# A change to a kernel

A Trainium2 kernel in raw Bass. Each change is traced through the code before it is run; then its result is given, and at the end why.

## The inputs

From the reference program:

~~~python
D_MODEL = 1024
BATCH = 1
SEQ = 1024
DEPTH = 1
DEC_BATCH = 1
DEC_SEQ = 256
PAST_LEN = 128
D_MIX = D_MODEL
D_CONV = D_MIX // 2
D_FOURIER = D_MIX - D_CONV
CONV_HEADS = 8
FOURIER_GROUPS = 8
FOURIER_GROUP_DIM = D_FOURIER // FOURIER_GROUPS
CONV_WIDTH = 3
CONV_PAD = (CONV_WIDTH - 1) // 2
D_IN = 3 * D_CONV + D_FOURIER
N_EXPERTS = 16
CAPACITY_FACTOR = 2
D_FF = 2816
EPS = 1e-6
kernel_name = "hybrid_conv_fourier_ec_encoder"
_drawn_inputs = setup_inputs
def setup_inputs(seed: int = 0) -> dict:
    key = jax.random.key(seed)
    ks = jax.random.split(key, 16)
    f32 = jnp.float32
    nrm = lambda k, shape, scale: jax.random.normal(k, shape, f32) * scale
    gain = lambda k, shape: 1.0 + 0.02 * jax.random.normal(k, shape, f32)
    return {
        "x_prompt": jax.random.normal(ks[0], (BATCH, SEQ, D_MODEL), f32),
        "x_sample": jax.random.normal(ks[1], (DEC_BATCH, DEC_SEQ, D_MODEL), f32),
        "norm_mix": gain(ks[2], (DEPTH, D_MODEL)),
        "w_in": nrm(ks[3], (DEPTH, D_MODEL, D_IN), D_MODEL ** -0.5),
        "conv_w": nrm(ks[4], (DEPTH, CONV_WIDTH, D_CONV), CONV_WIDTH ** -0.5),
        "g_conv": gain(ks[5], (DEPTH, D_CONV)),
        "g_fourier": gain(ks[6], (DEPTH, D_FOURIER)),
        "w_out": nrm(ks[7], (DEPTH, D_MIX, D_MODEL), D_MIX ** -0.5),
        "norm_ffn": gain(ks[8], (DEPTH, D_MODEL)),
        "w_router": nrm(ks[9], (DEPTH, D_MODEL, N_EXPERTS), D_MODEL ** -0.5),
        "w_gate": nrm(ks[10], (DEPTH, N_EXPERTS, D_MODEL, D_FF), D_MODEL ** -0.5),
        "w_up": nrm(ks[11], (DEPTH, N_EXPERTS, D_MODEL, D_FF), D_MODEL ** -0.5),
        "w_down": nrm(ks[12], (DEPTH, N_EXPERTS, D_FF, D_MODEL), D_FF ** -0.5),
        "norm_final": gain(ks[13], (D_MODEL,)),
    }
def setup_inputs(seed=0):
    import zlib
    import numpy as np
    out = dict(_drawn_inputs(seed))
    spreads = {}
    factors = {'g_conv': 4.461, 'g_fourier': 4.509, 'norm_ffn': 5.091, 'norm_final': 2.739}
    for name, (base, spread) in spreads.items():
        noise = np.random.default_rng([zlib.crc32(name.encode()), seed]).standard_normal(out[name].shape)
        drawn = base * np.exp(spread * noise) if base else spread * noise
        out[name] = __import__('jax').numpy.asarray(drawn.astype(out[name].dtype))
    for name, factor in factors.items():
        out[name] = (out[name] * factor).astype(out[name].dtype)
    return out
~~~

## The kernel

This version passes the check below. Parts that the changes do not touch are left out, as marked.

~~~python
from contextlib import ExitStack
import concourse.bass as bass
import numpy as np
from concourse import mybir
F32 = mybir.dt.float32
F32R = mybir.dt.float32r
U32 = mybir.dt.uint32
ALU = mybir.AluOpType
ACT = mybir.ActivationFunctionType
AX_X = mybir.AxisListType.X
P = 128
D = 1024
SEQ, DEC = 1024, 256
T = SEQ + DEC
TILES = T // P
DH = D // 2
GROUP = 64
KD = D // P
JH = DH // P
E = 16
F = 2816
FB = F // P
NC = FB // 2
CAP, CAPS = 2 * SEQ // E, 2 * DEC // E
C = CAP + CAPS
UNITS = 3 * NC
UNIT = 2 * D
RAW = 11
SPL = 3
EPS = 1e-6
HE = SEQ // 4 + 2
HO = SEQ // 4
SE = DEC // 4 + 2
SO = DEC // 4
LARGE = 2 * HE + 2 * HO
SMALL = 2 * SE + 2 * SO
HB = SEQ // 2 // P
AB_T = T
def build(nc, x, norm_mix, w_in, conv_w, g_conv, g_fourier, w_out, norm_ffn, w_router, w_gate, w_up, w_down,
          norm_final, dft_d, dft_s, out):
    acc = nc.dram_tensor("acc_dram", (T, D), F32).ap()
    xn_d = nc.dram_tensor("xn_dram", (T, D), F32).ap()
    x_t = x.rearrange("(t p) d -> t p d", p=P)
# ... lines 44 to 48 left out
    wout_v = w_out[0].rearrange("(k p) d -> k p d", p=P)
# ... lines 50 to 52 left out
    with ExitStack() as ctx:
        base = 16512
        def at(name, offset, shape, dt=F32):
            return nc.alloc_sbuf_tensor_at(name, shape, dt, offset=base + offset)
        def sem(name):
            return ctx.enter_context(nc.semaphore(name))
        KB = 1024
        hT_h = at("hT_h", 0, [P, KD, T], F32R)
        hT_l = at("hT_l", 40 * KB, [P, KD, T], F32R)
        Y_h = at("Y_h", 0, [P, JH, TILES, 2 * P], F32R)
        Y_l = at("Y_l", 40 * KB, [P, JH, TILES, 2 * P], F32R)
        yconv = at("yconv", 80 * KB, [P, JH, T])
        AB_h = at("AB_h", 100 * KB, [P, JH, T], F32R)
        AB_l = at("AB_l", 120 * KB, [P, JH, T], F32R)
        yfour = at("yfour", 120 * KB, [P, JH, T])
        xt = at("xt", 80 * KB, [P, TILES, D])
# ... lines 69 to 74 left out
        VW = T + 4
# ... lines 76 to 84 left out
        tsm = at("tsm", 100 * KB, [P, 2, SMALL], F32R)
        qf = at("qf", 103 * KB, [P, T])
        sqf = at("sqf", 108 * KB, [P, T])
        qcp = at("qcp", 113 * KB, [P, HE + HO + SE + SO])
        wo_raw = at("wo_raw", 116 * KB, [P, 2, DH])
        wof_h = at("wof_h", 0, [P, JH, D], F32R)
        wof_l = at("wof_l", 40 * KB, [P, JH, D], F32R)
        ysh = at("ysh", 16 * KB, [P, 2, KD, P], F32R)
        ysl = at("ysl", 24 * KB, [P, 2, KD, P], F32R)
# ... lines 94 to 99 left out
        AH = 64 + E
        A = at("A", 80 * KB, [AH, SEQ // 2])
# ... lines 102 to 111 left out
        GB = 2 * C
# ... lines 113 to 133 left out
        gm2 = at("gm2", M1 + 544, [P, KD])
        cw = at("cw", M1 + 576, [P, 3, JH])
        ones = at("ones", M1 + 640, [P, 2])
        eps = at("eps", M1 + 1312, [P, 1])
        rt2 = at("rt2", M1 + 1344, [P, 2])
# ... lines 139 to 153 left out
        ps = ctx.enter_context(nc.psum_tensor("ps", [P, 8, 512], F32))
        psf = ps[:, :, :].rearrange("p b n -> p (b n)")
        def bank(b, n=1):
            return psf[:, b * 512:(b + n) * 512]
        const_in = sem("const_in")
        gffn_in = sem("gffn_in")
        dd_in = sem("dd_in")
        tab_in = sem("tab_in")
        ident_ok = sem("ident_ok")
        x_in = [sem(f"x_in{t}") for t in range(TILES)]
        x_sq = sem("x_sq")
        x_rt = sem("x_rt")
        x_r = sem("x_r")
        xs_ok = sem("xs_ok")
        xT_ps = sem("xT_ps")
        hTh_ok = sem("hTh_ok")
        hTl_ok = sem("hTl_ok")
# ... lines 171 to 191 left out
        Yl_ok = sem("Yl_ok")
        ds_done = sem("ds_done")
        qcp_ok = sem("qcp_ok")
        yf_ok = sem("yf_ok")
        qf_ok = sem("qf_ok")
        qfs_ok = sem("qfs_ok")
        wo_in = [sem(f"wo_in{s}") for s in range(2)]
        woh_ok = sem("woh_ok")
        wol_ok = sem("wol_ok")
        r_in = [sem(f"r_in{s}") for s in range(2)]
        ysh_ok = sem("ysh_ok")
        ysl_ok = sem("ysl_ok")
        oc_done = sem("oc_done")
        of_done = sem("of_done")
# ... lines 206 to 247 left out
        lone = sem("lone")
# ... lines 249 to 256 left out
        last_out = [sem(f"last_out{s}") for s in range(2)]
        def three(eng, o, a_h, a_l, b_h, b_l, first, last):
            eng.matmul(o, a_h, b_h, start=first, stop=False, skip_group_check=True)
            eng.matmul(o, a_h, b_l, start=False, stop=False, skip_group_check=True)
            return eng.matmul(o, a_l, b_h, start=False, stop=last, skip_group_check=True)
        def final_tiles(i):
            return [t for t in range(TILES) if 2 * NC + 3 + min(t, TILES - 2) == i]
        block = ctx.enter_context(nc.Block())
        @block.sync
        def _(sp):
            sp.dma_start(gmix[:, :], norm_mix[0].rearrange("(k p) -> p k", p=P), allow_slow_non_contiguous=True).then_inc(const_in, 16)
            sp.dma_start(gm2[:, 0:JH], g_conv[0].rearrange("(k p) -> p k", p=P), allow_slow_non_contiguous=True).then_inc(const_in, 16)
            sp.dma_start(gm2[:, JH:KD], g_fourier[0].rearrange("(k p) -> p k", p=P), allow_slow_non_contiguous=True).then_inc(const_in, 16)
            for i in range(3):
                sp.dma_start(cw[:, i, :], conv_w[0, i].rearrange("(k p) -> p k", p=P), allow_slow_non_contiguous=True).then_inc(const_in, 16)
            for t in range(TILES):
                sp.dma_start(xt[:, t, :], x_t[t]).then_inc(x_in[t], 16)
            with sp.Fori(0, 2) as jj:
                for q in range(6):
# ... lines 276 to 279 left out
            for j in range(JH):
                sp.wait_ge(winl_ok, 12 + j + 1)
                sp.dma_start(win_raw[:, j % 2, :, :],
                             win_v[:, :, 3 * DH + P * j:3 * DH + P * (j + 1)]).then_inc(win_in[j % 2], 16)
            for n in range(2 * KD):
                if n < 2:
                    sp.wait_ge(dd_done, TILES)
                else:
                    sp.wait_ge(wol_ok, n - 1)
                sp.dma_start(wo_raw[:, n % 2, :], wout_v[n // 2][:, (n % 2) * DH:(n % 2 + 1) * DH]).then_inc(wo_in[n % 2], 16)
            sp.wait_ge(ds_done, 3 * JH)
            sp.dma_start(gffn[:, :], norm_ffn.partition_broadcast(P)[:, 0, :]).then_inc(gffn_in, 16)
            sp.dma_start(wr[:, :, :], w_router[0].rearrange("(k p) e -> p k e", p=P)).then_inc(gffn_in, 16)
            for s in range(2):
                sp.dma_start(xr[:, s, :], x_t[s]).then_inc(r_in[s], 16)
            with sp.Fori(0, TILES // 2 - 1) as tb:
                for s in range(2):
# ... lines 297 to 333 left out
        def _(pool):
# ... lines 335 to 359 left out
            sv_ = dft_s.rearrange("h p n -> p h n")
            pool.dma_start(tab_h[:, :, :].rearrange("p b n -> p (b n)"), sv_[:, 0, 0:HB * LARGE]).then_inc(tab_in, 16)
            pool.dma_start(tab_l[:, :, :].rearrange("p b n -> p (b n)"), sv_[:, 1, 0:HB * LARGE]).then_inc(tab_in, 16)
            pool.wait_ge(dd_done, TILES)
            pool.dma_start(tsm[:, :, :], sv_[:, :, HB * LARGE:]).then_inc(tab_in, 16)
            pool.memset(qf[:, :], 0.0).then_inc(qfs_ok, 1)
            pool.wait_ge(qfs_ok, 1)
            for j in range(JH):
                pool.wait_ge(yf_ok, 8 * (j + 1))
                pool.tensor_tensor(sqf[:, :], yfour[:, j, :], yfour[:, j, :], ALU.mult).then_inc(qfs_ok, 1)
                pool.wait_ge(qfs_ok, 2 * j + 2)
                pool.tensor_tensor(qf[:, :], qf[:, :], sqf[:, :], ALU.add).then_inc(qfs_ok, 1)
                pool.wait_ge(qfs_ok, 2 * j + 3)
            pool.sem_inc(qf_ok, 1)
            def gather(e, prior):
                if prior is not None:
                    pool.wait_ge(xg_ps, prior)
                pool.tensor_copy(gidx[:, 0:1], idxT[:, bass.ds(e, 1)]).then_inc(gi_ok, 1)
                pool.tensor_copy(gidx[:, 1:2], idxT[:, bass.ds(e + 32, 1)]).then_inc(gi_ok, 1)
                pool.wait_ge(gi_ok, e * 2 + 2)
                pool.sem_inc(lone, 1)
                pool.indirect_dma_start(xg[:, :], None, xn_d,
                                        bass.IndirectOffsetOnAxis(gidx[:, 0:1], 0)).then_inc(xg_in[0], 16)
                pool.indirect_dma_start(xgs[:, :], None, xn_d,
                                        bass.IndirectOffsetOnAxis(gidx[0:CAPS, 1:2], 0)).then_inc(xg_in[1], 16)
            def slots(e, first=False):
                if not first:
                    pool.wait_ge(added[0], e * 16)
                    pool.wait_ge(added[1], e * 16)
                pool.tensor_copy(sidx[:, 0:1], idxT[:, bass.ds(e, 1)]).then_inc(cg_ok, 1)
                pool.tensor_copy(sidx[:, 1:2], idxT[:, bass.ds(e + 32, 1)]).then_inc(cg_ok, 1)
                pool.tensor_copy(cgate[:, 0:1], gateT[:, bass.ds(e, 1)]).then_inc(cg_ok, 1)
                pool.tensor_copy(cgate[:, 1:2], gateT[:, bass.ds(e + 32, 1)]).then_inc(cg_ok, 1)
                pool.wait_ge(cg_ok, e * 4 + 4)
# ... lines 394 to 423 left out
            pool.wait_ge(fo_ok, TILES + 1)
            pool.indirect_dma_start(out, bass.IndirectOffsetOnAxis(sidx[:, 0:1], 0), yP[:, :], None).then_inc(last_out[0], 16)
            pool.wait_ge(fo_ok, TILES + 2)
            pool.indirect_dma_start(out, bass.IndirectOffsetOnAxis(sidx[0:CAPS, 1:2], 0), yS2[:, :], None).then_inc(last_out[1], 16)
            for s in range(2):
                pool.wait_ge(last_out[s], 16)
        @block.scalar
        def _(act):
            act.wait_ge(ident_ok, 4)
            def square_x(t):
                s = t % 2
                act.wait_ge(x_in[t], 16)
                if t >= 2:
                    act.wait_ge(xs_ok, t - 1)
                act.activation(sqj[:, :], xt[:, t, :], ACT.Square, accum_out=ss[:, s:s + 1]).then_inc(x_sq, 1)
                act.wait_ge(x_sq, t + 1)
                act.activation(rm[:, 0, s:s + 1], ss[:, s:s + 1], ACT.Sqrt, bias=eps[:, 0:1], scale=1.0 / D).then_inc(x_rt, 1)
            square_x(0)
            square_x(1)
            for t in range(TILES):
                if t + 2 < TILES:
                    square_x(t + 2)
                act.wait_ge(xT_ps, t + 1)
                act.activation(hT_h[:, :, t * P:(t + 1) * P],
                               bank(2 * (t % 2), 2).rearrange("p (k t) -> p k t", k=KD), ACT.Copy).then_inc(hTh_ok, 1)
            act.wait_ge(const_in, 96)
            def win_hi(n, slot, landed):
                act.wait_ge(win_in[slot], landed)
                act.wait_ge(u_done, n + 1)
                for k in range(KD):
                    last = act.activation(win_h[:, slot, k, :], win_raw[:, slot, k, :], ACT.Copy, scale=gmix[:, k:k + 1])
                last.then_inc(winh_ok, 1)
            win_hi(0, 0, 16)
            with act.Fori(0, 2) as jj:
                for q in range(6):
                    n, j = jj * 6 + q, jj * 2 + q // 3
                    win_hi(n + 1, (q + 1) % 2, jj * 48 + 16 * ((q + 1) // 2 + 1))
                    if q % 3 == 0:
                        act.wait_ge(u_done, n + 3)
                        act.wait_ge(v_ok, j + 1)
                        act.activation(uc[:, :], bank(3 * (q % 2), 3)[:, 0:T], ACT.Copy).then_inc(uc_ok, 1)
                    if q % 3 == 1:
                        act.wait_ge(v_ok, j + 2)
                        act.wait_ge(y_ok, j + 1)
                        act.activation(tc[:, :], v[:, 0:T + 2], ACT.Copy, scale=cw[:, 0, bass.ds(j, 1)]).then_inc(t_ok, 1)
            for j in range(JH):
# ... lines 470 to 478 left out
                act.activation(uc[:, 0:SEQ // 2], u[:, SEQ // 2:SEQ], ACT.Copy).then_inc(tmp_ok, 1)
                act.activation(uc[:, SEQ // 2:SEQ // 2 + DEC // 2], u[:, SEQ + DEC // 2:T], ACT.Copy).then_inc(tmp_ok, 1)
                act.wait_ge(ab_ok, 4 * (j + 1))
                act.activation(AB_h[:, j, :], tc[:, 0:T], ACT.Copy).then_inc(abh_ok, 1)
            act.wait_ge(nrm_ps, 1)
            act.activation(rm[:, 0, :], bank(7)[:, 0:TILES], ACT.Sqrt, bias=eps[:, 0:1], scale=1.0 / DH).then_inc(rn_rt, 1)
            act.wait_ge(abl_ok, JH)
            for t in range(TILES):
                act.wait_ge(dd_done, t + 1)
                act.activation(Y_h[:, :, t, :], bank(2 * (t % 2), 2).rearrange("p (j c) -> p j c", j=JH),
                               ACT.Copy).then_inc(Yh_ok, 1)
            def wo_hi(n):
                k, h = n // 2, n % 2
                act.wait_ge(wo_in[n % 2], 16 * (n // 2 + 1))
                dst = woc_h if k < JH else wof_h
                act.activation(dst[:, k % JH, h * DH:(h + 1) * DH], wo_raw[:, n % 2, :], ACT.Copy,
                               scale=gm2[:, k:k + 1]).then_inc(woh_ok, 1)
            act.wait_ge(u_done, 2 + 16)
            act.wait_ge(nrm_ps, 1)
            for j in range(JH):
                for i, (b, o, w) in enumerate(((5, 0, HE), (7, HE, HO))):
                    act.wait_ge(ds_done, 3 * j + i + 1)
                    if j:
                        act.wait_ge(yf_ok, 8 * (j - 1) + 2 * (i + 1))
                    act.activation(qcp[:, o:o + w], bank(b)[:, 0:w], ACT.Copy).then_inc(qcp_ok, 1)
                    wo_hi(4 * j + 2 * i)
                    wo_hi(4 * j + 2 * i + 1)
                act.wait_ge(ds_done, 3 * j + 3)
                if j:
                    act.wait_ge(yf_ok, 8 * j)
                act.activation(qcp[:, HE + HO:HE + HO + SE], bank(3)[:, SE:2 * SE], ACT.Copy).then_inc(qcp_ok, 1)
                act.activation(qcp[:, HE + HO + SE:], bank(3)[:, 2 * SE + SO:SMALL], ACT.Copy).then_inc(qcp_ok, 1)
            def stage_hi(t, s):
                act.wait_ge(of_done, t + 1)
                if isinstance(t, int) and t == 0:
                    act.wait_ge(ds_done, 3 * JH)
                for h, y in enumerate((yconv, yfour)):
                    act.activation(ysh[:, s, JH * h:JH * (h + 1), :], y[:, :, bass.ds(t * P, P)], ACT.Copy).then_inc(ysh_ok, 1)
            def rows(t, s, before, after):
                if after:
                    stage_hi(t + 1, 1 - s)
                if before:
                    act.wait_ge(nT_ps, t + 2)
                    act.wait_ge(lg_ps, t)
                    act.activation(xnT[:, :, :], bank(4, 2).rearrange("p (k t) -> p k t", k=KD), ACT.Copy).then_inc(nT_ok, 1)
                if before != "end":
                    act.wait_ge(x2_ok, t + 2)
                    act.activation(sq2[:, :], xr[:, s, :], ACT.Square, accum_out=ss[:, 2 + s:3 + s]).then_inc(ss_ok, 1)
                    act.wait_ge(ss_ok, t + 1)
                    act.activation(rt2[:, s:s + 1], ss[:, 2 + s:3 + s], ACT.Sqrt, bias=eps[:, 0:1], scale=1.0 / D).then_inc(rt_ok, 1)
            act.wait_ge(yf_ok, 8 * JH)
            stage_hi(0, 0)
            act.wait_ge(nrm_ps, 2)
            act.activation(rm[:, 1, :], bank(7)[:, 16:16 + TILES], ACT.Sqrt, bias=eps[:, 0:1], scale=1.0 / DH).then_inc(rn_rt, 1)
            rows(0, 0, False, True)
            with act.Fori(0, TILES // 2 - 1) as tb:
# ... lines 535 to 545 left out
            def split_hi(e, i):
                act.wait_ge(raw_in[i % RAW], e * (16 * UNITS // RAW) + 16 * (i // RAW + 1))
                if isinstance(e, int) and e == 0 and i < SPL:
                    act.wait_ge(routed, 1)
                else:
                    act.wait_ge(pe_unit, e * UNITS + (i - SPL + 1))
                act.activation(spl_h[:, i % SPL, :], raw[:, i % RAW, :], ACT.Copy).then_inc(sh_ok, 1)
            def gathered_hi(n):
                act.wait_ge(xg_ps, n)
                act.activation(xT[:, :, 0:C].rearrange("p (b k) c -> p b k c", b=4),
                               ps[:, 0:4, 0:2 * C].rearrange("p b (k c) -> p b k c", k=2), ACT.Copy).then_inc(xTh_ok, 1)
# ... lines 557 to 580 left out
            def product_hi(e, i):
                if i < 2 * NC and i % 2:
                    c = i // 2
                    act.wait_ge(p_ok, e * NC + (c + 1))
                    gb = g[:, 2 * c * GB:(2 * c + 2) * GB].rearrange("p (b n) -> p b n", b=2)
                    act.activation(gb[:, :, P:P + C], pv[:, :, :], ACT.Copy).then_inc(gh_ok, 1)
            def square_rows(t, rows):
                n = rows.shape[0]
                act.activation(fsq[0:n, :], rows, ACT.Square, accum_out=fss[0:n, t:t + 1]).then_inc(fs_ok, 1)
                act.wait_ge(fs_ok, t + 1)
                act.activation(frt[0:n, t:t + 1], fss[0:n, t:t + 1], ACT.Sqrt, bias=eps[0:n, 0:1], scale=1.0 / D).then_inc(frt_ok, 1)
# ... lines 592 to 620 left out
        def _(dve):
            def scale_x(t):
                s = t % 2
                dve.wait_ge(x_rt, t + 1)
                dve.reciprocal(rr[:, s:s + 1], rm[:, 0, s:s + 1]).then_inc(x_r, 1)
                dve.wait_ge(x_r, t + 1)
                if t >= 2:
                    dve.wait_ge(xT_ps, t - 1)
                dve.tensor_scalar(xs[:, s, :], xt[:, t, :], rr[:, s:s + 1], None, ALU.mult).then_inc(xs_ok, 1)
            scale_x(0)
            for t in range(TILES):
                if t + 1 < TILES:
                    scale_x(t + 1)
                dve.wait_ge(hTh_ok, t + 1)
                hs = slice(t * P, (t + 1) * P)
                dve.tensor_tensor(hT_l[:, :, hs], bank(2 * (t % 2), 2).rearrange("p (k t) -> p k t", k=KD),
                                  hT_h[:, :, hs].bitcast(F32), ALU.subtract).then_inc(hTl_ok, 1)
            def win_lo(n, slot):
                dve.wait_ge(winh_ok, n + 1)
                for k in range(KD):
                    last = dve.scalar_tensor_tensor(out=win_l[:, slot, k, :], in0=win_raw[:, slot, k, :],
                                                    scalar=gmix[:, k:k + 1], in1=win_h[:, slot, k, :].bitcast(F32),
                                                    op0=ALU.mult, op1=ALU.subtract)
                last.then_inc(winl_ok, 1)
            dve.wait_ge(const_in, 96)
            dve.wait_ge(pad_ok, 2)
            win_lo(0, 0)
            with dve.Fori(0, 2) as jj:
                for q in range(6):
                    n, j = jj * 6 + q, jj * 2 + q // 3
# ... lines 651 to 667 left out
            for j in range(JH):
# ... lines 669 to 681 left out
                dve.wait_ge(abh_ok, j + 1)
                dve.tensor_tensor(AB_l[:, j, :], tc[:, 0:T], AB_h[:, j, :].bitcast(F32), ALU.subtract).then_inc(abl_ok, 1)
            dve.wait_ge(rn_rt, 1)
            dve.reciprocal(rn[:, 0, :], rm[:, 0, :]).then_inc(rn_a, 1)
            for t in range(TILES):
                dve.wait_ge(Yh_ok, t + 1)
                dve.tensor_tensor(Y_l[:, :, t, :], bank(2 * (t % 2), 2).rearrange("p (j c) -> p j c", j=JH),
                                  Y_h[:, :, t, :].bitcast(F32), ALU.subtract).then_inc(Yl_ok, 1)
            def wo_lo(n):
                k, h = n // 2, n % 2
                dve.wait_ge(woh_ok, n + 1)
                hi, lo = ((woc_h, woc_l) if k < JH else (wof_h, wof_l))
                cs = slice(h * DH, (h + 1) * DH)
                dve.scalar_tensor_tensor(out=lo[:, k % JH, cs], in0=wo_raw[:, n % 2, :], scalar=gm2[:, k:k + 1],
                                         in1=hi[:, k % JH, cs].bitcast(F32), op0=ALU.mult, op1=ALU.subtract).then_inc(wol_ok, 1)
            for j in range(JH):
                yp, ysm = yfour[:, j, 0:SEQ], yfour[:, j, SEQ:T]
                pairs = ((yp[:, 0:SEQ // 2 + 1:2], yp[:, SEQ - 2:SEQ // 2:-2], bank(4), 0, SEQ // 4 + 1, 1, SEQ // 4),
                         (yp[:, 1:SEQ // 2:2], yp[:, SEQ - 1:SEQ // 2:-2], bank(6), HE, SEQ // 4, 0, SEQ // 4))
                for i, (up_, down_, b, o, w, r0, r1) in enumerate(pairs):
                    dve.wait_ge(qcp_ok, 4 * j + i + 1)
                    dve.tensor_tensor(up_, b[:, 0:w], qcp[:, o:o + w], ALU.subtract).then_inc(yf_ok, 1)
                    dve.tensor_tensor(down_, b[:, r0:r1], qcp[:, o + r0:o + r1], ALU.add).then_inc(yf_ok, 1)
                    wo_lo(4 * j + 2 * i)
                    wo_lo(4 * j + 2 * i + 1)
                dve.wait_ge(qcp_ok, 4 * j + 4)
                o = HE + HO
                b = bank(3)
                H = DEC // 4
                dve.tensor_tensor(ysm[:, 0:DEC // 2 + 1:2], b[:, 0:H + 1], qcp[:, o:o + H + 1], ALU.subtract).then_inc(yf_ok, 1)
                dve.tensor_tensor(ysm[:, DEC - 2:DEC // 2:-2], b[:, 1:H], qcp[:, o + 1:o + H], ALU.add).then_inc(yf_ok, 1)
                o, b = o + SE, b[:, 2 * SE:]
                dve.tensor_tensor(ysm[:, 1:DEC // 2:2], b[:, 0:H], qcp[:, o:o + H], ALU.subtract).then_inc(yf_ok, 1)
                dve.tensor_tensor(ysm[:, DEC - 1:DEC // 2:-2], b[:, 0:H], qcp[:, o:o + H], ALU.add).then_inc(yf_ok, 1)
            def stage_lo(t, s):
                dve.wait_ge(ysh_ok, t * 2 + 2)
                for h, y in enumerate((yconv, yfour)):
                    hs = slice(JH * h, JH * (h + 1))
                    dve.tensor_tensor(ysl[:, s, hs, :], y[:, :, bass.ds(t * P, P)], ysh[:, s, hs, :].bitcast(F32),
                                      ALU.subtract).then_inc(ysl_ok, 1)
            def rows(t, s, before, after):
                if after:
                    stage_lo(t + 1, 1 - s)
                if before != "end":
                    slot_in = t * 8 + (16 - 8 * s)
                    dve.wait_ge(r_in[s], slot_in)
                    dve.wait_ge(oc_done, t + 1)
                    dve.scalar_tensor_tensor(out=xr[:, s, :], in0=bank(0, 2), scalar=rn[:, 0, bass.ds(t, 1)],
                                             in1=xr[:, s, :], op0=ALU.mult, op1=ALU.add).then_inc(x1_ok, 1)
                    dve.wait_ge(x1_ok, t + 2)
                    dve.wait_ge(of_done, t + 3)
                    dve.scalar_tensor_tensor(out=xr[:, s, :], in0=bank(2, 2), scalar=rn[:, 1, bass.ds(t, 1)],
                                             in1=xr[:, s, :], op0=ALU.mult, op1=ALU.add).then_inc(x2_ok, 1)
                    dve.wait_ge(x2_ok, t + 2)
                    dve.wait_ge(rt_ok, t + 1)
                    dve.reciprocal(rr[:, 2 + s:3 + s], rt2[:, s:s + 1]).then_inc(rr_ok, 1)
                    dve.wait_ge(rr_ok, t + 1)
                    dve.wait_ge(nT_ps, t + 1)
                    dve.wait_ge(xn_out[s], slot_in)
                    dve.scalar_tensor_tensor(out=xn[:, s, :], in0=xr[:, s, :], scalar=rr[:, 2 + s:3 + s],
                                             in1=gffn[:, :], op0=ALU.mult, op1=ALU.mult).then_inc(xn_ok, 1)
                if before:
                    dve.wait_ge(lg_ps, t + 1)
                    dve.tensor_copy(aff[:, 0, bass.ds(t - 1, 1), :], bank(6)[:, 0:E]).then_inc(lg_ok, 1)
            stage_lo(0, 0)
            dve.wait_ge(rn_rt, 2)
            dve.reciprocal(rn[:, 1, :], rm[:, 1, :]).then_inc(rn_a, 1)
            dve.wait_ge(rn_a, 2)
# ... lines 750 to 802 left out
            def split_lo(e, i):
                dve.wait_ge(sh_ok, e * UNITS + (i + 1))
                dve.tensor_tensor(spl_l[:, i % SPL, :], raw[:, i % RAW, :], spl_h[:, i % SPL, :].bitcast(F32),
                                  ALU.subtract).then_inc(sl_ok, 1)
            def gathered_lo(n):
                dve.wait_ge(xTh_ok, n)
                dve.tensor_tensor(xT[:, :, C:2 * C].rearrange("p (b k) c -> p b k c", b=4),
                                  ps[:, 0:4, 0:2 * C].rearrange("p b (k c) -> p b k c", k=2),
                                  xT[:, :, 0:C].rearrange("p (b k) c -> p b k c", b=4).bitcast(F32),
                                  ALU.subtract).then_inc(xTl_ok, 1)
# ... lines 813 to 836 left out
            def product_lo(e, i):
                if i < 2 * NC and i % 2:
                    c = i // 2
                    dve.wait_ge(gh_ok, e * NC + (c + 1))
                    gb = g[:, 2 * c * GB:(2 * c + 2) * GB].rearrange("p (b n) -> p b n", b=2)
                    gf = gb.bitcast(F32)
                    dve.tensor_tensor(gb[:, :, 0:P], pv[:, :, 0:P], gf[:, :, P:2 * P], ALU.subtract).then_inc(gl_ok, 1)
                    dve.tensor_tensor(gb[:, :, P + C:GB], pv[:, :, P:C], gf[:, :, 2 * P:P + C], ALU.subtract).then_inc(gl_ok, 1)
            def norm_rows(t, rows):
                n = rows.shape[0]
                dve.wait_ge(frt_ok, t + 1)
                dve.reciprocal(frr[0:n, t:t + 1], frt[0:n, t:t + 1]).then_inc(fr_ok, 1)
                dve.wait_ge(fr_ok, t + 1)
                dve.scalar_tensor_tensor(out=rows, in0=rows, scalar=frr[0:n, t:t + 1], in1=gfin[0:n, :],
                                         op0=ALU.mult, op1=ALU.mult).then_inc(fo_ok, 1)
# ... lines 852 to 883 left out
        def _(pe):
# ... lines 885 to 892 left out
            def project(slot):
                u = bank(3 * slot, 3)
                for k in range(KD):
                    for i, (w, h) in enumerate(((win_h, hT_h), (win_h, hT_l), (win_l, hT_h))):
                        for t0 in range(0, T, 512):
                            t1 = min(t0 + 512, T)
                            last = pe.matmul(u[:, t0:t1], w[:, slot, k, :], h[:, k, t0:t1],
                                             start=(k == 0 and i == 0), stop=(k == KD - 1 and i == 2), skip_group_check=True)
                last.then_inc(u_done, 1)
# ... lines 902 to 922 left out
            def norm_sums(q, col):
                for t in range(TILES):
                    last = pe.matmul(bank(7)[:, col + t:col + t + 1], q[:, t * P:(t + 1) * P], ones[:, 0:1],
                                     start=True, stop=True)
                last.then_inc(nrm_ps, 1)
            pe.wait_ge(q_ok, 1)
            norm_sums(qc, 0)
            pe.wait_ge(dd_in, 16)
            pe.wait_ge(abl_ok, JH)
            for t in range(TILES):
                if t >= 2:
                    pe.wait_ge(Yl_ok, t - 1)
                ts = slice(t * P, (t + 1) * P)
                for j in range(JH):
                    last = three(pe, bank(2 * (t % 2), 2)[:, j * 2 * P:(j + 1) * 2 * P], AB_h[:, j, ts], AB_l[:, j, ts],
                                 dd[:, 0, :], dd[:, 1, :], True, True)
                last.then_inc(dd_done, 1)
            pe.wait_ge(tab_in, 48)
            pe.wait_ge(Yl_ok, TILES)
            pe.wait_ge(rn_rt, 1)
            for j in range(JH):
                for i in range(2):
                    if j:
                        pe.wait_ge(yf_ok, 8 * (j - 1) + 2 * (i + 1))
                    for trig in range(2):
                        w = (HE, HO)[i]
                        o = i * 2 * HE + trig * w
                        cs = slice(trig * P, (trig + 1) * P)
                        for b in range(HB):
                            y = i * HB + b
                            last = three(pe, bank(4 + 2 * i + trig)[:, 0:w], Y_h[:, j, y, cs], Y_l[:, j, y, cs],
                                         tab_h[:, b, o:o + w], tab_l[:, b, o:o + w], b == 0, b == HB - 1)
                    last.then_inc(ds_done, 1)
                if j:
                    pe.wait_ge(yf_ok, 8 * j)
                for i in range(2):
                    for trig in range(2):
                        w = (SE, SO)[i]
                        o = i * 2 * SE + trig * w
                        cs = slice(trig * P, (trig + 1) * P)
                        y = 2 * HB + i
                        last = three(pe, bank(3)[:, o:o + w], Y_h[:, j, y, cs], Y_l[:, j, y, cs],
                                     tsm[:, 0, o:o + w], tsm[:, 1, o:o + w], True, True)
                last.then_inc(ds_done, 1)
            def half(t, s, h, done):
                wh, wl = ((woc_h, woc_l), (wof_h, wof_l))[h]
                for k in range(JH):
                    for n in range(2):
                        cs = slice(n * 512, (n + 1) * 512)
                        last = three(pe, bank(2 * h + n), ysh[:, s, JH * h + k, :], ysl[:, s, JH * h + k, :],
                                     wh[:, k, cs], wl[:, k, cs], k == 0, k == JH - 1)
                last.then_inc(done, 1)
            def rows(t, s, before):
                if before != "end":
                    pe.wait_ge(ysl_ok, t * 2 + 1)
                    pe.wait_ge(x1_ok, t + 1)
                    half(t, s, 0, oc_done)
                if not before:
                    pe.wait_ge(yf_ok, 8 * JH)
                    pe.wait_ge(qf_ok, 1)
                    norm_sums(qf, 16)
                if before:
                    pe.wait_ge(xn_ok, t + 2)
                    for k in range(KD):
                        last = pe.transpose(bank(4, 2)[:, k * P:(k + 1) * P], xn[:, 1 - s, k * P:(k + 1) * P], ident[:, :])
                    last.then_inc(nT_ps, 1)
                if before != "end":
                    pe.wait_ge(ysl_ok, t * 2 + 2)
                    pe.wait_ge(x2_ok, t + 1)
                    half(t, s, 1, of_done)
                if before:
                    pe.wait_ge(nT_ok, t)
                    if not (isinstance(t, int) and t == 1):
                        pe.wait_ge(lg_ok, t - 1)
                    for k in range(KD):
                        last = pe.matmul(bank(6)[:, 0:E], xnT[:, k, :], wr[:, k, :], start=(k == 0), stop=(k == KD - 1))
                    last.then_inc(lg_ps, 1)
            pe.wait_ge(wol_ok, 2 * KD)
            rows(0, 0, False)
            pe.wait_ge(gffn_in, 32)
            rows(1, 1, True)
# ... lines 1004 to 1014 left out
            def gathered(n):
                pe.wait_ge(xg_in[0], n * 16)
                pe.wait_ge(xg_in[1], n * 16)
                for k in range(KD):
                    o = ps[:, k // 2, (k % 2) * C:(k % 2 + 1) * C]
                    pe.transpose(o[:, 0:CAP], xg[:, k * P:(k + 1) * P], ident[:, :])
                    last = pe.transpose(o[:, CAP:C], xgs[:, k * P:(k + 1) * P], ident[0:CAPS, 0:CAPS])
                last.then_inc(xg_ps, 1)
# ... lines 1023 to 1075 left out
def split12(a):
    a = a.astype(np.float32)
    bits = a.view(np.uint32).astype(np.uint64)
    hi = (((bits + 0x800) >> 12) << 12).astype(np.uint32).view(np.float32)
    return hi, a - hi
# ... lines 1081 to 1089 left out
    def along(n):
        s = np.arange(n // 2)
        even, odd = 2 * np.arange(n // 4 + 2), 2 * np.arange(n // 4) + 1
        a, b = (2 * np.pi * (np.outer(s, f) % n) / n for f in (even, odd))
        return np.concatenate([np.cos(a), np.sin(a), np.cos(b), np.sin(b)], axis=1) / np.sqrt(n * GROUP)
# ... lines 1095 to 1097 left out
_INS = ["norm_mix", "w_in", "conv_w", "g_conv", "g_fourier", "w_out", "norm_ffn", "w_router", "w_gate", "w_up",
        "w_down", "norm_final"]
def kernel(**inputs):
# ... lines 1101 to 1109 left out
    for name, a in named.items():
        arrays[f"in_{name}_dram"] = a
        args[name] = nc.dram_tensor(f"in_{name}_dram", a.shape, mybir.dt.from_np(a.dtype), kind="ExternalInput").ap()
    args["out"] = nc.dram_tensor("out_0_dram", (T, D), F32, kind="ExternalOutput").ap()
# ... lines 1114 to 1118 left out
~~~

## The check

Each version is built for the chip and then run in the instruction-level simulator with its race detector on. The run must end, and the outputs must be finite and agree with the reference within bounds. A version can fail by a data race, a semaphore race, a deadlock, NaN or inf, wrong values, a read of memory that it has not written, or a refusal by the build. The simulator fills memory that was never written with NaN and refuses most reads of bytes that still belong to an earlier tile. The race detector takes semaphore waits and drains, with what follows from them, as order. Queue order serves between TensorE's matmuls and transposes, except in the row-tile case below; on another engine it does not order a compute instruction's write after an earlier compute instruction's read, whatever the distance. It also counts as data races, when nothing orders them, two engines on one PSUM bank and 32-partition quadrant, reads included; two matmuls from different row tiles of one tiling mode into one bank and quadrant; and two Pool instructions in which different Q7 cores both read or both write the same 16 partitions, the cores being counted from each operand's start partition. A wait on an engine's compute instruction covers its earlier compute instructions. Most reads of SBUF or PSUM bytes last written under another tensor's name are refused, padding included.

## Change 1, to the kernel above

~~~diff
--- before.py
+++ after.py
@@ -86,7 +86,7 @@
         qf = at("qf", 103 * KB, [P, T])
         sqf = at("sqf", 108 * KB, [P, T])
         qcp = at("qcp", 113 * KB, [P, HE + HO + SE + SO])
-        wo_raw = at("wo_raw", 116 * KB, [P, 2, DH])
+        wo_raw = [at(f"wo_raw{s}", o, [P, DH]) for s, o in enumerate((116 * KB, 118 * KB, 204 * KB + 256))]
         wof_h = at("wof_h", 0, [P, JH, D], F32R)
         wof_l = at("wof_l", 40 * KB, [P, JH, D], F32R)
         ysh = at("ysh", 16 * KB, [P, 2, KD, P], F32R)
@@ -195,7 +195,7 @@
         yf_ok = sem("yf_ok")
         qf_ok = sem("qf_ok")
         qfs_ok = sem("qfs_ok")
-        wo_in = [sem(f"wo_in{s}") for s in range(2)]
+        wo_in = [sem(f"wo_in{s}") for s in range(3)]
         woh_ok = sem("woh_ok")
         wol_ok = sem("wol_ok")
         r_in = [sem(f"r_in{s}") for s in range(2)]
@@ -264,12 +264,14 @@
         block = ctx.enter_context(nc.Block())
         @block.sync
         def _(sp):
+            for t in range(4):
+                sp.dma_start(xt[:, t, :], x_t[t]).then_inc(x_in[t], 16)
             sp.dma_start(gmix[:, :], norm_mix[0].rearrange("(k p) -> p k", p=P), allow_slow_non_contiguous=True).then_inc(const_in, 16)
             sp.dma_start(gm2[:, 0:JH], g_conv[0].rearrange("(k p) -> p k", p=P), allow_slow_non_contiguous=True).then_inc(const_in, 16)
             sp.dma_start(gm2[:, JH:KD], g_fourier[0].rearrange("(k p) -> p k", p=P), allow_slow_non_contiguous=True).then_inc(const_in, 16)
             for i in range(3):
                 sp.dma_start(cw[:, i, :], conv_w[0, i].rearrange("(k p) -> p k", p=P), allow_slow_non_contiguous=True).then_inc(const_in, 16)
-            for t in range(TILES):
+            for t in range(4, TILES):
                 sp.dma_start(xt[:, t, :], x_t[t]).then_inc(x_in[t], 16)
             with sp.Fori(0, 2) as jj:
                 for q in range(6):
@@ -282,11 +284,11 @@
                 sp.dma_start(win_raw[:, j % 2, :, :],
                              win_v[:, :, 3 * DH + P * j:3 * DH + P * (j + 1)]).then_inc(win_in[j % 2], 16)
             for n in range(2 * KD):
-                if n < 2:
+                if n < 3:
                     sp.wait_ge(dd_done, TILES)
                 else:
-                    sp.wait_ge(wol_ok, n - 1)
-                sp.dma_start(wo_raw[:, n % 2, :], wout_v[n // 2][:, (n % 2) * DH:(n % 2 + 1) * DH]).then_inc(wo_in[n % 2], 16)
+                    sp.wait_ge(wol_ok, n - 2)
+                sp.dma_start(wo_raw[n % 3][:, :], wout_v[n // 2][:, (n % 2) * DH:(n % 2 + 1) * DH]).then_inc(wo_in[n % 3], 16)
             sp.wait_ge(ds_done, 3 * JH)
             sp.dma_start(gffn[:, :], norm_ffn.partition_broadcast(P)[:, 0, :]).then_inc(gffn_in, 16)
             sp.dma_start(wr[:, :, :], w_router[0].rearrange("(k p) e -> p k e", p=P)).then_inc(gffn_in, 16)
@@ -430,6 +432,7 @@
         @block.scalar
         def _(act):
             act.wait_ge(ident_ok, 4)
+            act.activation(rt2[:, 0:1], eps[:, 0:1], ACT.Sqrt).then_inc(lone, 1)
             def square_x(t):
                 s = t % 2
                 act.wait_ge(x_in[t], 16)
@@ -438,22 +441,23 @@
                 act.activation(sqj[:, :], xt[:, t, :], ACT.Square, accum_out=ss[:, s:s + 1]).then_inc(x_sq, 1)
                 act.wait_ge(x_sq, t + 1)
                 act.activation(rm[:, 0, s:s + 1], ss[:, s:s + 1], ACT.Sqrt, bias=eps[:, 0:1], scale=1.0 / D).then_inc(x_rt, 1)
-            square_x(0)
-            square_x(1)
-            for t in range(TILES):
-                if t + 2 < TILES:
-                    square_x(t + 2)
-                act.wait_ge(xT_ps, t + 1)
-                act.activation(hT_h[:, :, t * P:(t + 1) * P],
-                               bank(2 * (t % 2), 2).rearrange("p (k t) -> p k t", k=KD), ACT.Copy).then_inc(hTh_ok, 1)
-            act.wait_ge(const_in, 96)
             def win_hi(n, slot, landed):
                 act.wait_ge(win_in[slot], landed)
                 act.wait_ge(u_done, n + 1)
                 for k in range(KD):
                     last = act.activation(win_h[:, slot, k, :], win_raw[:, slot, k, :], ACT.Copy, scale=gmix[:, k:k + 1])
                 last.then_inc(winh_ok, 1)
-            win_hi(0, 0, 16)
+            square_x(0)
+            square_x(1)
+            for t in range(TILES):
+                if t + 2 < TILES:
+                    square_x(t + 2)
+                elif t == TILES - 2:
+                    act.wait_ge(const_in, 96)
+                    win_hi(0, 0, 16)
+                act.wait_ge(xT_ps, t + 1)
+                act.activation(hT_h[:, :, t * P:(t + 1) * P],
+                               bank(2 * (t % 2), 2).rearrange("p (k t) -> p k t", k=KD), ACT.Copy).then_inc(hTh_ok, 1)
             with act.Fori(0, 2) as jj:
                 for q in range(6):
                     n, j = jj * 6 + q, jj * 2 + q // 3
@@ -485,14 +489,19 @@
             act.wait_ge(abl_ok, JH)
             for t in range(TILES):
                 act.wait_ge(dd_done, t + 1)
-                act.activation(Y_h[:, :, t, :], bank(2 * (t % 2), 2).rearrange("p (j c) -> p j c", j=JH),
+                act.activation(Y_h[:, :, t, :], bank(2 * (t % 3), 2).rearrange("p (j c) -> p j c", j=JH),
                                ACT.Copy).then_inc(Yh_ok, 1)
             def wo_hi(n):
                 k, h = n // 2, n % 2
-                act.wait_ge(wo_in[n % 2], 16 * (n // 2 + 1))
+                act.wait_ge(wo_in[n % 3], 16 * (n // 3 + 1))
                 dst = woc_h if k < JH else wof_h
-                act.activation(dst[:, k % JH, h * DH:(h + 1) * DH], wo_raw[:, n % 2, :], ACT.Copy,
+                act.activation(dst[:, k % JH, h * DH:(h + 1) * DH], wo_raw[n % 3][:, :], ACT.Copy,
                                scale=gm2[:, k:k + 1]).then_inc(woh_ok, 1)
+            def stage_hi(t, s, hs=(0, 1)):
+                act.wait_ge(of_done, t + 1)
+                for h in hs:
+                    y = (yconv, yfour)[h]
+                    act.activation(ysh[:, s, JH * h:JH * (h + 1), :], y[:, :, bass.ds(t * P, P)], ACT.Copy).then_inc(ysh_ok, 1)
             act.wait_ge(u_done, 2 + 16)
             act.wait_ge(nrm_ps, 1)
             for j in range(JH):
@@ -506,14 +515,10 @@
                 act.wait_ge(ds_done, 3 * j + 3)
                 if j:
                     act.wait_ge(yf_ok, 8 * j)
+                if j == JH - 1:
+                    stage_hi(0, 0, (0,))
                 act.activation(qcp[:, HE + HO:HE + HO + SE], bank(3)[:, SE:2 * SE], ACT.Copy).then_inc(qcp_ok, 1)
                 act.activation(qcp[:, HE + HO + SE:], bank(3)[:, 2 * SE + SO:SMALL], ACT.Copy).then_inc(qcp_ok, 1)
-            def stage_hi(t, s):
-                act.wait_ge(of_done, t + 1)
-                if isinstance(t, int) and t == 0:
-                    act.wait_ge(ds_done, 3 * JH)
-                for h, y in enumerate((yconv, yfour)):
-                    act.activation(ysh[:, s, JH * h:JH * (h + 1), :], y[:, :, bass.ds(t * P, P)], ACT.Copy).then_inc(ysh_ok, 1)
             def rows(t, s, before, after):
                 if after:
                     stage_hi(t + 1, 1 - s)
@@ -527,7 +532,7 @@
                     act.wait_ge(ss_ok, t + 1)
                     act.activation(rt2[:, s:s + 1], ss[:, 2 + s:3 + s], ACT.Sqrt, bias=eps[:, 0:1], scale=1.0 / D).then_inc(rt_ok, 1)
             act.wait_ge(yf_ok, 8 * JH)
-            stage_hi(0, 0)
+            stage_hi(0, 0, (1,))
             act.wait_ge(nrm_ps, 2)
             act.activation(rm[:, 1, :], bank(7)[:, 16:16 + TILES], ACT.Sqrt, bias=eps[:, 0:1], scale=1.0 / DH).then_inc(rn_rt, 1)
             rows(0, 0, False, True)
@@ -627,14 +632,6 @@
                 if t >= 2:
                     dve.wait_ge(xT_ps, t - 1)
                 dve.tensor_scalar(xs[:, s, :], xt[:, t, :], rr[:, s:s + 1], None, ALU.mult).then_inc(xs_ok, 1)
-            scale_x(0)
-            for t in range(TILES):
-                if t + 1 < TILES:
-                    scale_x(t + 1)
-                dve.wait_ge(hTh_ok, t + 1)
-                hs = slice(t * P, (t + 1) * P)
-                dve.tensor_tensor(hT_l[:, :, hs], bank(2 * (t % 2), 2).rearrange("p (k t) -> p k t", k=KD),
-                                  hT_h[:, :, hs].bitcast(F32), ALU.subtract).then_inc(hTl_ok, 1)
             def win_lo(n, slot):
                 dve.wait_ge(winh_ok, n + 1)
                 for k in range(KD):
@@ -642,9 +639,18 @@
                                                     scalar=gmix[:, k:k + 1], in1=win_h[:, slot, k, :].bitcast(F32),
                                                     op0=ALU.mult, op1=ALU.subtract)
                 last.then_inc(winl_ok, 1)
-            dve.wait_ge(const_in, 96)
+            scale_x(0)
+            for t in range(TILES):
+                if t + 1 < TILES:
+                    scale_x(t + 1)
+                else:
+                    dve.wait_ge(const_in, 96)
+                    win_lo(0, 0)
+                dve.wait_ge(hTh_ok, t + 1)
+                hs = slice(t * P, (t + 1) * P)
+                dve.tensor_tensor(hT_l[:, :, hs], bank(2 * (t % 2), 2).rearrange("p (k t) -> p k t", k=KD),
+                                  hT_h[:, :, hs].bitcast(F32), ALU.subtract).then_inc(hTl_ok, 1)
             dve.wait_ge(pad_ok, 2)
-            win_lo(0, 0)
             with dve.Fori(0, 2) as jj:
                 for q in range(6):
                     n, j = jj * 6 + q, jj * 2 + q // 3
@@ -685,15 +691,22 @@
             dve.reciprocal(rn[:, 0, :], rm[:, 0, :]).then_inc(rn_a, 1)
             for t in range(TILES):
                 dve.wait_ge(Yh_ok, t + 1)
-                dve.tensor_tensor(Y_l[:, :, t, :], bank(2 * (t % 2), 2).rearrange("p (j c) -> p j c", j=JH),
+                dve.tensor_tensor(Y_l[:, :, t, :], bank(2 * (t % 3), 2).rearrange("p (j c) -> p j c", j=JH),
                                   Y_h[:, :, t, :].bitcast(F32), ALU.subtract).then_inc(Yl_ok, 1)
             def wo_lo(n):
                 k, h = n // 2, n % 2
                 dve.wait_ge(woh_ok, n + 1)
                 hi, lo = ((woc_h, woc_l) if k < JH else (wof_h, wof_l))
                 cs = slice(h * DH, (h + 1) * DH)
-                dve.scalar_tensor_tensor(out=lo[:, k % JH, cs], in0=wo_raw[:, n % 2, :], scalar=gm2[:, k:k + 1],
+                dve.scalar_tensor_tensor(out=lo[:, k % JH, cs], in0=wo_raw[n % 3][:, :], scalar=gm2[:, k:k + 1],
                                          in1=hi[:, k % JH, cs].bitcast(F32), op0=ALU.mult, op1=ALU.subtract).then_inc(wol_ok, 1)
+            def stage_lo(t, s, parts=(0, 1)):
+                for h in parts:
+                    dve.wait_ge(ysh_ok, t * 2 + (h + 1))
+                    y = (yconv, yfour)[h]
+                    hs = slice(JH * h, JH * (h + 1))
+                    dve.tensor_tensor(ysl[:, s, hs, :], y[:, :, bass.ds(t * P, P)], ysh[:, s, hs, :].bitcast(F32),
+                                      ALU.subtract).then_inc(ysl_ok, 1)
             for j in range(JH):
                 yp, ysm = yfour[:, j, 0:SEQ], yfour[:, j, SEQ:T]
                 pairs = ((yp[:, 0:SEQ // 2 + 1:2], yp[:, SEQ - 2:SEQ // 2:-2], bank(4), 0, SEQ // 4 + 1, 1, SEQ // 4),
@@ -704,6 +717,8 @@
                     dve.tensor_tensor(down_, b[:, r0:r1], qcp[:, o + r0:o + r1], ALU.add).then_inc(yf_ok, 1)
                     wo_lo(4 * j + 2 * i)
                     wo_lo(4 * j + 2 * i + 1)
+                if j == JH - 1:
+                    stage_lo(0, 0, (0,))
                 dve.wait_ge(qcp_ok, 4 * j + 4)
                 o = HE + HO
                 b = bank(3)
@@ -713,12 +728,6 @@
                 o, b = o + SE, b[:, 2 * SE:]
                 dve.tensor_tensor(ysm[:, 1:DEC // 2:2], b[:, 0:H], qcp[:, o:o + H], ALU.subtract).then_inc(yf_ok, 1)
                 dve.tensor_tensor(ysm[:, DEC - 1:DEC // 2:-2], b[:, 0:H], qcp[:, o:o + H], ALU.add).then_inc(yf_ok, 1)
-            def stage_lo(t, s):
-                dve.wait_ge(ysh_ok, t * 2 + 2)
-                for h, y in enumerate((yconv, yfour)):
-                    hs = slice(JH * h, JH * (h + 1))
-                    dve.tensor_tensor(ysl[:, s, hs, :], y[:, :, bass.ds(t * P, P)], ysh[:, s, hs, :].bitcast(F32),
-                                      ALU.subtract).then_inc(ysl_ok, 1)
             def rows(t, s, before, after):
                 if after:
                     stage_lo(t + 1, 1 - s)
@@ -743,7 +752,7 @@
                 if before:
                     dve.wait_ge(lg_ps, t + 1)
                     dve.tensor_copy(aff[:, 0, bass.ds(t - 1, 1), :], bank(6)[:, 0:E]).then_inc(lg_ok, 1)
-            stage_lo(0, 0)
+            stage_lo(0, 0, (1,))
             dve.wait_ge(rn_rt, 2)
             dve.reciprocal(rn[:, 1, :], rm[:, 1, :]).then_inc(rn_a, 1)
             dve.wait_ge(rn_a, 2)
@@ -930,14 +939,14 @@
             pe.wait_ge(dd_in, 16)
             pe.wait_ge(abl_ok, JH)
             for t in range(TILES):
-                if t >= 2:
-                    pe.wait_ge(Yl_ok, t - 1)
+                if t >= 3:
+                    pe.wait_ge(Yl_ok, t - 2)
                 ts = slice(t * P, (t + 1) * P)
                 for j in range(JH):
-                    last = three(pe, bank(2 * (t % 2), 2)[:, j * 2 * P:(j + 1) * 2 * P], AB_h[:, j, ts], AB_l[:, j, ts],
+                    last = three(pe, bank(2 * (t % 3), 2)[:, j * 2 * P:(j + 1) * 2 * P], AB_h[:, j, ts], AB_l[:, j, ts],
                                  dd[:, 0, :], dd[:, 1, :], True, True)
                 last.then_inc(dd_done, 1)
-            pe.wait_ge(tab_in, 48)
+            pe.wait_ge(tab_in, 32)
             pe.wait_ge(Yl_ok, TILES)
             pe.wait_ge(rn_rt, 1)
             for j in range(JH):
@@ -955,6 +964,8 @@
                     last.then_inc(ds_done, 1)
                 if j:
                     pe.wait_ge(yf_ok, 8 * j)
+                else:
+                    pe.wait_ge(tab_in, 48)
                 for i in range(2):
                     for trig in range(2):
                         w = (SE, SO)[i]
@@ -977,10 +988,6 @@
                     pe.wait_ge(ysl_ok, t * 2 + 1)
                     pe.wait_ge(x1_ok, t + 1)
                     half(t, s, 0, oc_done)
-                if not before:
-                    pe.wait_ge(yf_ok, 8 * JH)
-                    pe.wait_ge(qf_ok, 1)
-                    norm_sums(qf, 16)
                 if before:
                     pe.wait_ge(xn_ok, t + 2)
                     for k in range(KD):
@@ -989,7 +996,13 @@
                 if before != "end":
                     pe.wait_ge(ysl_ok, t * 2 + 2)
                     pe.wait_ge(x2_ok, t + 1)
+                    if not before:
+                        pe.wait_ge(wol_ok, 2 * KD)
                     half(t, s, 1, of_done)
+                if not before:
+                    pe.wait_ge(yf_ok, 8 * JH)
+                    pe.wait_ge(qf_ok, 1)
+                    norm_sums(qf, 16)
                 if before:
                     pe.wait_ge(nT_ok, t)
                     if not (isinstance(t, int) and t == 1):
@@ -997,7 +1010,7 @@
                     for k in range(KD):
                         last = pe.matmul(bank(6)[:, 0:E], xnT[:, k, :], wr[:, k, :], start=(k == 0), stop=(k == KD - 1))
                     last.then_inc(lg_ps, 1)
-            pe.wait_ge(wol_ok, 2 * KD)
+            pe.wait_ge(wol_ok, KD)
             rows(0, 0, False)
             pe.wait_ge(gffn_in, 32)
             rows(1, 1, True)
~~~

### Trace

1. The diff, hunk by hunk.
 - `wo_raw` becomes three named [P, DH] tensors at 116 KB, 118 KB and 204 KB + 256. `wo_in` gets three semaphores.
 - SP loads x tiles 0..3 before the constants. The `wo_raw` DMAs use `n % 3` and wait `wol_ok, n - 2`.
 - ACT adds a Sqrt from `eps` into `rt2[:, 0:1]` with `lone`. `win_hi(0, 0, 16)` moves inside the hT loop at t = 8.
 - The Y loop banks become `2 * (t % 3)`. `stage_hi` and `stage_lo` are split by half, and half 0 is staged inside the j = 3 trip.
 - DVE runs `win_lo(0, 0)` at t = 9.
 - PE's dd loop waits `Yl_ok, t - 2` from t = 3. `tab_in` is waited at 32, then at 48 before the j = 0 small products.
 - `norm_sums(qf, 16)` follows `half(t, s, 1, ...)`. `wol_ok` is waited at KD, then at 2*KD.

2. Does the third `wo_raw` fit? It starts at 16512 + 204*1024 + 256 = 225664 and ends at 227712, below the 229376 bytes of a partition. Its neighbours at that offset are in left-out lines, so nothing is concluded about an overlap there.

3. Ring of three. For n = 0, 1, 2 the DMA waits `dd_done, 10`, so the AB_h bytes at 116..120 KB have been consumed by PE. For n = 3 it waits `wol_ok, 1`, so `wo_lo(0)` is finished, and that followed `woh_ok, 1`, so both readers of slot 0 are done. For n = 8 it waits 6, covering `wo_lo(5)`, slot 2. For n = 15 it waits 13, covering `wo_lo(12)`, slot 0. The ACT side waits `16 * (n // 3 + 1)`: n = 0 gives 16, n = 8 gives 48 on `wo_in[2]`, n = 15 gives 96 on `wo_in[0]` (its sixth load). Each slot's semaphore has one load in flight, so these counts are exact.

4. Constants and x loads. Each `x_in[t]` has one DMA. `const_in` still totals 96 and both waits ask for the full total. Reordering SP changes no count.

5. The new Sqrt reads `eps` after `ident_ok, 4`, the same wait that precedes the `eps` read in `square_x`. Its output column is rewritten by ACT in `rows`, after many completion waits that follow from it, such as PE and DVE progress based on later ACT increments. No printed wait uses `lone`.

6. `win_hi(0, 0, 16)` at t = 8. Can it block the transposes? ACT waits `const_in`, `win_in[0]` and `u_done, 1`. Tile 9's square was issued at t = 7, DVE's `scale_x(9)` comes at its t = 8 before `hTh_ok, 9`, and PE tile 9 needs only earlier lows. So PE can run through its transposes even while ACT waits for the seed of `u_done`. DVE at t = 9 waits `winh_ok, 1`, which ACT issues before `hTh_ok, 9`. No cycle is formed. The addresses of `win_h` and `win_l` are left out.

7. Three bank pairs for Y. Tiles 0, 1, 2, 3 take banks 0-1, 2-3, 4-5, 0-1. At t = 3 PE waits `Yl_ok, 1`: tile 0 has been read by DVE, and by ACT before it through `Yh_ok, 1`. At t = 9 it waits 7, covering tile 6, also banks 0-1. Banks 4-5 last held a projection. `abl_ok, JH` comes after the final AB values, whose producers read those banks. Before the `ds` loop `Yl_ok, TILES` frees banks 4-5 again.

8. Early staging. `ysh` half 0 of slot 0 lies at 16..18 KB and `ysl` at 24..26 KB, both inside Y_h (0..40 KB). At j = 3 ACT has waited `ds_done, 12`, which is every PE read of Y. DVE waits `ysh_ok, 1`, which follows from that. DVE had already finished `wo_lo(15)`, which needs ACT's `wo_hi(15)`, issued before the staging. Neither engine waits on the other in a ring. `yconv` was finished before `ab_ok`, already waited by ACT.

9. PE's `rows(0, 0, False)`. `wol_ok, 8` means n = 0..7, k = 0..3, all of woc. Half 0 writes banks 0-1, free since `Yl_ok, 10`. Half 1 writes banks 2-3 while bank 3 carries the small products. `ysl_ok, 2` follows DVE's last bank 3 reads, and `ysh_ok, 2` follows ACT's. `wol_ok, 16` covers wof. Then `norm_sums` writes bank 7 after `yf_ok, 32`. ACT's `nrm_ps, 2` wait comes after `stage_hi(0, 0, (1,))`, so half 1 has its inputs before ACT stops. No deadlock.

10. `tab_in`. Pool issues three DMAs on this one semaphore: `tab_h` (+16), `tab_l` (+16), then `pool.wait_ge(dd_done, TILES)`, then `tsm` (+16). Question: does `pe.wait_ge(tab_in, 32)` mean that `tab_h` and `tab_l` have landed? Pool never waits on `tab_in` before issuing `tsm`; its only gate is `dd_done, 10`. PE raises `dd_done` to 10 itself and only then reaches the wait for 32. So at that wait `tsm` may already be in flight.

11. The values. If `tab_h` has given 16, `tab_l` 10 and `tsm` 6, the semaphore reads 32 with six engines' shares of `tab_l` missing. The Trainium skill's DMA page states that the 16 engines finish independently, that DMAs are not ordered by sharing a queue, and that two DMAs in flight sharing one semaphore can fill each other's count. Does any other wait order them? `dd_done` depends on AB, `dd_in` and `Yl_ok`, none on `tab_h` or `tab_l`. `Yl_ok, TILES` and `rn_rt, 1` do not either. The old wait for 48 was the full total and unambiguous. The new 48 before the small products is also the total, but it comes after PE has read `tab_h[:, b, ...]` and `tab_l[:, b, ...]`.

12. Weighing. The remaining changed counts close. The wait for 32 can be met by different sets of increments on every schedule in which nothing orders `tsm` after the two tables, which is what the printed code gives. In a timed run the tables probably land long before, so the values would probably be right. The ambiguity is in the order itself, and a detector that tracks which increments can meet a wait should report it. The unordered read of `tab_l` is the consequence, a data race behind the same wait; the semaphore race is met first. The forecast is a semaphore race at `pe.wait_ge(tab_in, 32)`.

Verdict before the run: it fails with a semaphore race (chance of passing: 11 in 100).

### Result

The version failed with a semaphore race.

~~~text
SemaphoreRace: PE (I-4557) waits for semaphore $103 tab_in >= 32, which can be met by Pool (I-654) (incremented it to 16), Pool (I-655) (incremented it to 32) and also by Pool (I-655) (incremented it to 32), Pool (I-657) (incremented it to 48): on hardware the wait may pass after either.
~~~

## Trying a fix

Steps 10 and 11 found this: I-654 and I-655 load `tab_h` and `tab_l`, I-657 loads `tsm`, and PE's I-4557 waits `tab_in >= 32`. I-657 must be ordered after both table loads; a Pool wait for 32 before it supplies that without another semaphore.

~~~diff
--- before.py
+++ after.py
@@ -364,4 +364,5 @@
             pool.dma_start(tab_l[:, :, :].rearrange("p b n -> p (b n)"), sv_[:, 1, 0:HB * LARGE]).then_inc(tab_in, 16)
             pool.wait_ge(dd_done, TILES)
+            pool.wait_ge(tab_in, 32)
             pool.dma_start(tsm[:, :, :], sv_[:, :, HB * LARGE:]).then_inc(tab_in, 16)
             pool.memset(qf[:, :], 0.0).then_inc(qfs_ok, 1)
~~~

Pool's wait for 32 can be met only by both table loads in full, so the `tsm` increment follows everything that PE's wait counts, and 48 remains the full total. No cycle arises, since the tables are issued before the wait. The risk is a fault hidden so far: the left-out neighbours of the third `wo_raw`, a left-out wait on `lone`, or `win_lo(0, 0)` running before `pad_ok, 2`. Chance of passing: 85 in 100.

The patched version passed the check.

The run confirms that one Pool wait removes the ambiguity and that no other fault the check can see was hidden behind it; the patched version was not run on a chip. The patch cures the fault and keeps the early wait for 32. It gives up the overlap of the `tsm` load, and of the `qf` memset after it, with table loads still in flight. A semaphore for `tsm` alone would keep that overlap, and an order of I-657 after PE's wait for 32 would be safe too, so "must be ordered after both table loads" was stricter than the rule. The forecast's risks around the third `wo_raw`, `lone` and `pad_ok` rested partly on left-out lines; none showed.

## Why change 1 failed

The rule is on the Trainium skill's DMA page: each of a DMA's engines counts on its own, so two DMAs in flight on one semaphore can fill each other's count. Before the change PE waited for 48, the full total of the three loads, so no increment could stand in for another. A chip is exposed to the fault too: the large products could use stale table bytes. How often was not run, and the tables are issued far earlier, so it may be rare.

The trace in hindsight. The forecast was right, and steps 10 and 11 decided it. Both hold: only `dd_done` gated `tsm`, and the sum 16 + 10 + 6 = 32 leaves six shares of `tab_l` missing. The unordered read of the tables that the trace named as the consequence is closed by the same wait in the patched version. Steps 6, 7 and 8 lean on left-out lines: the transposes and seed of `u_done`, the AB producers, and the writer of `yconv`. The patched version keeps those changes, so its pass settles them for the simulator, along with the third `wo_raw` slot of step 2.

To carry over. When a wait on a semaphore shared by several DMAs is lowered from the full total to a partial one, check that every later DMA's increments are ordered after that wait or after the increments that it counts. If they are ordered after neither, they can stand in for those of an earlier DMA. In the patched version `tsm` may still be in flight at PE's wait, which is safe because it was issued after both tables had landed.
